# A change to a kernel

A Trainium2 kernel in raw Bass. Each change is traced through the code before it is run; then its result is given, and at the end why.

## The reference

~~~python
import jax, jax.numpy as jnp
from jax import lax
import numpy as np
D_MODEL = 1024
BATCH = 1
SEQ = 1024
DEPTH = 1
RET_HEADS = 4
RET_DK = 128
RET_DV = 256
RET_CHUNK = 128
RET_QK = RET_HEADS * RET_DK
RET_V = RET_HEADS * RET_DV
ROPE_BASE = 10000.0
CONV_WIDTH = 1024
CONV_K = 3
IN_SPLITS = (RET_QK, RET_QK, RET_V, RET_V, CONV_WIDTH, CONV_WIDTH, CONV_WIDTH, D_MODEL, D_MODEL)
IN_WIDTH = 2 * RET_QK + 2 * RET_V + 3 * CONV_WIDTH + 2 * D_MODEL
PEER_HEADS = 8
PEER_NKEYS = 128
PEER_NEXPERTS = PEER_NKEYS * PEER_NKEYS
PEER_QDIM = 256
PEER_HALF = PEER_QDIM // 2
PEER_TOPK = 16
PEER_TOK_BLOCK = 128
PLE_DIM = 256
EPS = 1e-6
kernel_name = "hybrid_retention_shortconv_peer_block"
def rms_norm(x, g):
    xf = x.astype(jnp.float32)
    y = xf * lax.rsqrt(jnp.mean(xf * xf, axis=-1, keepdims=True) + EPS)
    return (y * g.astype(jnp.float32)).astype(x.dtype)
def rotary(x):
    s, half = x.shape[1], x.shape[-1] // 2
    inv = ROPE_BASE ** (-jnp.arange(half, dtype=jnp.float32) / half)
    ang = jnp.arange(s, dtype=jnp.float32)[:, None] * inv[None, :]
    cos = jnp.cos(ang)[None, :, None, :]
    sin = jnp.sin(ang)[None, :, None, :]
    x1, x2 = x[..., :half], x[..., half:]
    out = jnp.concatenate([x1 * cos - x2 * sin, x1 * sin + x2 * cos], axis=-1)
    return out.astype(x.dtype)
def chunkwise_retention(q, k, v):
    b, s, h, dk = q.shape
    dv = v.shape[-1]
    c = RET_CHUNK
    n = s // c
    log_gamma = jnp.log1p(-(2.0 ** (-5.0 - jnp.arange(h, dtype=jnp.float32))))
    pos = jnp.arange(c, dtype=jnp.float32)
    diff = pos[:, None] - pos[None, :]
    causal = diff >= 0
    decay = jnp.where(causal[None], jnp.exp(log_gamma[:, None, None] * jnp.where(causal, diff, 0.0)[None]), 0.0)
    xi = jnp.exp(log_gamma[:, None] * (pos[None, :] + 1.0))
    zeta = jnp.exp(log_gamma[:, None] * (c - 1.0 - pos[None, :]))
    chunk_decay = jnp.exp(log_gamma * c)
    qc = q.reshape(b, n, c, h, dk)
    kc = k.reshape(b, n, c, h, dk)
    vc = v.reshape(b, n, c, h, dv)
    scores = jnp.einsum('bnihd,bnjhd->bnhij', qc, kc).astype(jnp.float32) * decay[None, None]
    intra = jnp.einsum('bnhij,bnjhe->bnihe', scores, vc.astype(jnp.float32))
    kv = jnp.einsum('bnjhd,hj,bnjhe->bnhde', kc.astype(jnp.float32), zeta, vc.astype(jnp.float32))
    def step(state, kv_n):
        return state * chunk_decay[None, :, None, None] + kv_n, state
    init = jnp.zeros((b, h, dk, dv), jnp.float32)
    _, prev = lax.scan(step, init, jnp.moveaxis(kv, 1, 0))
    prev = jnp.moveaxis(prev, 0, 1)
    cross = jnp.einsum('bnihd,hi,bnhde->bnihe', qc.astype(jnp.float32), xi, prev)
    return (intra + cross).reshape(b, s, h, dv)
def head_group_norm(y):
    mu = jnp.mean(y, axis=-1, keepdims=True)
    yc = y - mu
    return yc * lax.rsqrt(jnp.mean(yc * yc, axis=-1, keepdims=True) + EPS)
def causal_short_conv(z, w, bias):
    width = z.shape[-1]
    y = lax.conv_general_dilated(z, w[:, None, :].astype(z.dtype), window_strides=(1,),
                                 padding=[(CONV_K - 1, 0)],
                                 dimension_numbers=('NWC', 'WIO', 'NWC'),
                                 feature_group_count=width)
    return y + bias.astype(z.dtype)
def peer_ffn(a, w_q, k1, k2, u, v):
    b, s, d = a.shape
    t = b * s
    af = a.reshape(t, d)
    q = (af @ w_q).reshape(t, PEER_HEADS, 2, PEER_HALF)
    s1 = jnp.einsum('thd,hnd->thn', q[:, :, 0], k1).astype(jnp.float32)
    s2 = jnp.einsum('thd,hnd->thn', q[:, :, 1], k2).astype(jnp.float32)
    v1, i1 = lax.top_k(s1, PEER_TOPK)
    v2, i2 = lax.top_k(s2, PEER_TOPK)
    cand_s = (v1[..., :, None] + v2[..., None, :]).reshape(t, PEER_HEADS, PEER_TOPK * PEER_TOPK)
    cand_i = (i1[..., :, None] * PEER_NKEYS + i2[..., None, :]).reshape(t, PEER_HEADS, PEER_TOPK * PEER_TOPK)
    top_s, top_pos = lax.top_k(cand_s, PEER_TOPK)
    idx = jnp.take_along_axis(cand_i, top_pos, axis=-1)
    gate = jax.nn.softmax(top_s, axis=-1)
    n_sel = PEER_HEADS * PEER_TOPK
    nb = t // PEER_TOK_BLOCK
    idx = idx.reshape(nb, PEER_TOK_BLOCK, n_sel)
    gate = gate.reshape(nb, PEER_TOK_BLOCK, n_sel)
    xb_all = af.reshape(nb, PEER_TOK_BLOCK, d)
    def block(args):
        xb, ib, gb = args
        ue = jnp.take(u, ib, axis=0)
        act = jax.nn.gelu(jnp.einsum('td,ted->te', xb, ue).astype(jnp.float32), approximate=False)
        ve = jnp.take(v, ib, axis=0)
        return jnp.einsum('te,ted->td', (gb * act).astype(xb.dtype), ve)
    out = lax.map(block, (xb_all, idx, gate))
    return out.reshape(b, s, d)
def setup_inputs(seed: int = 0) -> dict:
    key = jax.random.key(seed)
    ks = jax.random.split(key, 24)
    f32 = jnp.float32
    nrm = lambda k, shape, scale: jax.random.normal(k, shape, f32) * scale
    return {
        "x": nrm(ks[0], (BATCH, SEQ, D_MODEL), 1.0),
        "p": nrm(ks[1], (DEPTH, BATCH, SEQ, PLE_DIM), 1.0),
        "g_mix": 1.0 + nrm(ks[2], (DEPTH, D_MODEL), 0.01),
        "w_in": nrm(ks[3], (DEPTH, D_MODEL, IN_WIDTH), D_MODEL ** -0.5),
        "conv_w": nrm(ks[4], (DEPTH, CONV_K, CONV_WIDTH), CONV_K ** -0.5),
        "conv_b": nrm(ks[5], (DEPTH, CONV_WIDTH), 0.01),
        "w_ret_up": nrm(ks[6], (DEPTH, RET_V, D_MODEL), RET_V ** -0.5),
        "w_conv_up": nrm(ks[7], (DEPTH, CONV_WIDTH, D_MODEL), CONV_WIDTH ** -0.5),
        "w_out": nrm(ks[8], (DEPTH, D_MODEL, D_MODEL), D_MODEL ** -0.5),
        "g_ffn": 1.0 + nrm(ks[9], (DEPTH, D_MODEL), 0.01),
        "w_peer_q": nrm(ks[10], (DEPTH, D_MODEL, PEER_HEADS * PEER_QDIM), D_MODEL ** -0.5),
        "peer_k1": nrm(ks[11], (DEPTH, PEER_HEADS, PEER_NKEYS, PEER_HALF), PEER_HALF ** -0.5),
        "peer_k2": nrm(ks[12], (DEPTH, PEER_HEADS, PEER_NKEYS, PEER_HALF), PEER_HALF ** -0.5),
        "peer_u": nrm(ks[13], (DEPTH, PEER_NEXPERTS, D_MODEL), D_MODEL ** -0.5),
        "peer_v": nrm(ks[14], (DEPTH, PEER_NEXPERTS, D_MODEL), 0.5),
        "g_ple": 1.0 + nrm(ks[15], (DEPTH, D_MODEL), 0.01),
        "w_ple_proj": nrm(ks[16], (DEPTH, PLE_DIM, D_MODEL), PLE_DIM ** -0.5),
        "w_ple_gate": nrm(ks[17], (DEPTH, D_MODEL, D_MODEL), D_MODEL ** -0.5),
        "g_final": 1.0 + nrm(ks[18], (D_MODEL,), 0.01),
    }
def reference(x, p, g_mix, w_in, conv_w, conv_b, w_ret_up, w_conv_up, w_out, g_ffn,
              w_peer_q, peer_k1, peer_k2, peer_u, peer_v, g_ple, w_ple_proj, w_ple_gate, g_final):
    b, s, d = x.shape
    offsets = np.cumsum(IN_SPLITS)[:-1].tolist()
    h = x
    for i in range(DEPTH):
        a = rms_norm(h, g_mix[i])
        proj = a @ w_in[i]
        q, k, v, g_ret, cb, cc, ch, gate_r, gate_c = jnp.split(proj, offsets, axis=-1)
        q = rotary(q.reshape(b, s, RET_HEADS, RET_DK))
        k = rotary(k.reshape(b, s, RET_HEADS, RET_DK)) * (RET_DK ** -0.5)
        v = v.reshape(b, s, RET_HEADS, RET_DV)
        ret = head_group_norm(chunkwise_retention(q, k, v)).reshape(b, s, RET_V)
        ret = (jax.nn.silu(g_ret.astype(jnp.float32)) * ret).astype(x.dtype)
        y_ret = ret @ w_ret_up[i]
        z = causal_short_conv(cc * ch, conv_w[i], conv_b[i])
        y_conv = (cb * z) @ w_conv_up[i]
        merged = jax.nn.sigmoid(gate_r) * y_ret + jax.nn.sigmoid(gate_c) * y_conv
        h = h + merged @ w_out[i]
        h = h + peer_ffn(rms_norm(h, g_ffn[i]), w_peer_q[i], peer_k1[i], peer_k2[i], peer_u[i], peer_v[i])
        ple = p[i] @ w_ple_proj[i]
        h = h + jax.nn.sigmoid(rms_norm(h, g_ple[i]) @ w_ple_gate[i]) * ple
    return rms_norm(h, g_final)
_drawn_inputs = setup_inputs
def setup_inputs(seed=0):
    import zlib
    import numpy as np
    out = dict(_drawn_inputs(seed))
    spreads = {}
    factors = {'conv_b': 3.753, 'g_ffn': 2.716, 'g_ple': 8.0, 'g_final': 5.812}
    for name, (base, spread) in spreads.items():
        noise = np.random.default_rng([zlib.crc32(name.encode()), seed]).standard_normal(out[name].shape)
        drawn = base * np.exp(spread * noise) if base else spread * noise
        out[name] = __import__('jax').numpy.asarray(drawn.astype(out[name].dtype))
    for name, factor in factors.items():
        out[name] = (out[name] * factor).astype(out[name].dtype)
    return out
~~~

## The kernel

This version passes the check below. Parts that the changes do not touch are left out, as marked.

~~~python
import collections
from contextlib import ExitStack
import numpy as np
import concourse.bass as bass
from concourse import mybir
F32 = mybir.dt.float32
F32R = mybir.dt.float32r
BF16 = mybir.dt.bfloat16
U32 = mybir.dt.uint32
ALU = mybir.AluOpType
ACT = mybir.ActivationFunctionType
AX_X = mybir.AxisListType.X
P = 128
D = 1024
T = 1024
DC = D // P
HALF = 512
HEADS, DK, DV = 4, 128, 256
# ... lines 19 to 23 left out
EPS = 1e-6
# ... lines 25 to 42 left out
NS = 3
TS = NS * P
TDN = T - TS
# ... lines 46 to 57 left out
WIDTH = (TS, TDN)
START = (0, TS)
CHUNKS = (TS // CHUNK, TDN // CHUNK)
# ... lines 61 to 90 left out
    homes, before, turn, last, used = [], [], [], {}, collections.Counter()
# ... lines 92 to 105 left out
class Scratch:
    def __init__(self, uses, filled, before):
        self.uses, self.filled0, self.before = uses, filled, before
    def at(self, name):
        return [n for n, _ in self.uses].index(name)
    def slot(self, name):
        return self.uses[self.at(name)][1]
    def filled(self, name):
        return self.filled0 + self.at(name) + 1
# ... lines 115 to 117 left out
    def drained(self, name):
        return self.free(name) + 1
# ... lines 120 to 132 left out
class Steps:
    def __init__(self, eng, sem):
        self.eng, self.sem, self.n, self.k = eng, sem, 0, 0
    def mark(self, ins):
        ins.then_inc(self.sem, 1)
        self.n, self.k = self.n + 1, self.k + 1
# ... lines 139 to 141 left out
    def enter(self, i, per):
        saved = (self.n, self.k)
        self.n, self.k = self.n + i * per, 0
        return saved, per
# ... lines 146 to 149 left out
def build(nc, x_t, p_t, stream, u_rows, v_rows, key_t, gains, conv_c, rope, head_c, shape_c, out_t,
          score_d, act_d, gate_d, res_d):
    with ExitStack() as ctx:
        def sem(name):
            return ctx.enter_context(nc.semaphore(name))
# ... lines 155 to 179 left out
        eps_t = lay("eps_t", [P, 1], F32)
# ... lines 181 to 189 left out
        for ps in range(2):
# ... lines 191 to 199 left out
        nt0, rowb, sg, pbuf, z = [], [], [], [], []
# ... lines 201 to 217 left out
        for ps in range(2):
# ... lines 219 to 281 left out
        actb = nc.alloc_sbuf_tensor_at("actb", [P, 2, TDN], F32, offset=set2 + 56 * 1024)
        v_hi, v_lo, h_hi, h_lo, h32 = [], [], [], [], []
        for u in range(2):
# ... lines 285 to 287 left out
            h_hi.append(lay(f"h_hi{u}", [P, EG, TDN], F32R))
            h_lo.append(lay(f"h_lo{u}", [P, EG, TDN], F32R))
            h32.append(nc.alloc_sbuf_tensor_at(f"h32_{u}", [P, EG, TDN], F32,
# ... lines 291 to 294 left out
        p_raw = lay("p_raw", [P, 2, T], F32)
        lay = region(set1)
        ple = lay("ple", [P, DC, T], F32)
        p_hi = lay("p_hi", [P, 2, T], F32R)
        p_lo = lay("p_lo", [P, 2, T], F32R)
        fg = lay("fg", [P, 2, T], F32)
        lay = region(set2)
        b_hi = lay("b_hi", [P, DC, T], F32R)
        b_lo = lay("b_lo", [P, DC, T], F32R)
        main = [psum("main0"), psum("main1")]
        scr = [psum("scr0"), psum("scr1")]
        def cols(t, ps):
            return t[:, 0:TS] if ps == 0 else t[:, :].rearrange("p (a n) -> p a n", a=2)[:, :, 0:HD]
# ... lines 308 to 329 left out
        scr_filled = sem("scr_filled")
        scr_drained = [sem("scr_drained0"), sem("scr_drained1")]
        consts_in = sem("consts_in")
        rope_in = [sem("rope_in0"), sem("rope_in1")]
        stat_filled = sem("stat_filled")
        stat_drained = sem("stat_drained")
        x_in = [[sem(f"x_in{ps}_{c}") for c in range(DC)] for ps in range(2)]
        ones_set = sem("ones_set")
        sq_done = sem("sq_done")
        sq_added = sem("sq_added")
        std_done = sem("std_done")
        row_made = sem("row_made")
        row_hi = sem("row_hi")
        row_lo = sem("row_lo")
        norm_lo = [sem("norm_lo_dve"), sem("norm_lo_pool")]
        dve_step = sem("dve_step")
        headc_in = sem("headc_in")
        kq_ready = sem("kq_ready")
        qxi_ready = sem("qxi_ready")
        states_ready = sem("states_ready")
        ysum_ready = sem("ysum_ready")
        centered = sem("centered")
        ysq_ready = sem("ysq_ready")
        ysqsum_ready = sem("ysqsum_ready")
        gstd_done = sem("gstd_done")
        ret_ready = sem("ret_ready")
        sig_ready = sem("sig_ready")
        merged_done = sem("merged_done")
        z_ready = sem("z_ready")
        z_hi = sem("z_hi")
        z_used = sem("z_used")
# ... lines 361 to 456 left out
        def _(pool):
# ... lines 458 to 470 left out
            def odd_rows(norm, first, dst_lo, dst_hi, src):
                for c in range(1, DC, 2):
                    pool.wait_ge(row_hi, first + c + 1)
# ... lines 474 to 543 left out
        def _(pe):
            def tile_mm(tile, use, s, rhs_hi, rhs_lo, ready=None, norm=None, amid=None, parts=FULL):
                pe.wait_ge(tile_split, tile + 1)
                pe.wait_ge(main_drained[s], use + 1)
                for c in range(DC):
                    if ready is not None:
                        pe.wait_ge(row_lo, ready + c + 1)
                    if norm is not None:
                        pe.wait_ge(norm_lo[c % 2], 4 * norm + c // 2 + 1)
# ... lines 553 to 562 left out
            def fill(m, name):
                pe.wait_ge(scr_drained[m.slot(name)], m.free(name))
# ... lines 565 to 570 left out
            def column_mean(m, name, ones, src, w):
                mean_into(fill(m, name), ones, src, w).then_inc(scr_filled, 1)
            def norm_mean(norm, ps, slot):
                pe.wait_ge(sq_added, DC * (norm + 1))
                mean_into(scr[slot], ones_d, nt2[ps], (TS, TDN, T)[ps]).then_inc(stat_filled, 1)
            for q in (main_drained[0], main_drained[1], scr_drained[0], scr_drained[1]):
# ... lines 577 to 581 left out
            def out_part(m, h, ps, e):
                slot = fill(m, f"o{e}")
# ... lines 584 to 591 left out
                last.then_inc(scr_filled, 1)
            def to_tokens(m, ps, name, src):
                slot = fill(m, name)
                for n in range(CHUNKS[ps]):
                    last = pe.transpose(slot[:, n * P:(n + 1) * P], src[:, n * P:(n + 1) * P], ident[:, :])
                last.then_inc(scr_filled, 1)
            def head(h, ps, first=False):
                m = retention_scratch(h, ps)
                tile, use, heads = 2 * S1 * ps + 6 * h, S1 * ps + 3 * h, HEADS * ps + h
                at, hi, lo = PARTS[ps], a_hi[ps], a_lo[ps]
                tile_mm(tile, use, 0, hi, lo, norm=2 * ps if first else None, parts=at)
                if not first:
                    pe.wait_ge(states_ready, heads)
                    pe.wait_ge(scr_drained[0], m.free("o0"))
# ... lines 606 to 610 left out
                if not first:
                    pe.wait_ge(ysum_ready, heads)
                    column_mean(m, "mean", ones_v, nt2[ps], WIDTH[ps])
                pe.wait_ge(kq_ready, 2 * heads + 1)
                to_tokens(m, ps, "kT", kT[ps])
                pe.wait_ge(kq_ready, 2 * heads + 2)
                slot = fill(m, "scores")
# ... lines 618 to 620 left out
                last.then_inc(scr_filled, 1)
                tile_mm(tile + 3, use + 1, 1, hi, lo, parts=at)
                if not first:
                    pe.wait_ge(ysqsum_ready, heads)
# ... lines 625 to 631 left out
                pe.wait_ge(scr_drained[1], m.drained("v1"))
                slot = fill(m, "kv")
# ... lines 634 to 636 left out
                last.then_inc(scr_filled, 1)
            def key_scores(h, s, ps):
                m = query_scratch(h, ps)
                pe.wait_ge(main_drained[s], S1 * ps + Q_PAIR + h + 2)
                slot = fill(m, f"s{s}")
# ... lines 642 to 644 left out
                last.then_inc(scr_filled, 1)
# ... lines 646 to 695 left out
            pe.wait_ge(scr_drained[1], SCRATCH_R[1] + 1)
            norm_mean(1, 0, 1)
            pe.wait_ge(scr_drained[0], SCRATCH_R[0] + 1)
            pe.wait_ge(stat_drained, 2)
# ... lines 700 to 714 left out
            pe.wait_ge(stat_drained, 3)
# ... lines 716 to 718 left out
            pe.wait_ge(stat_drained, 4)
# ... lines 720 to 724 left out
            def quarter(m, half, first=None):
                for w in range(2):
                    pe.wait_ge(oh_act, 2 * m + w + 1)
                    pe.wait_ge(gates_drained, 2 * m + w + 1)
                    if w == 0 and first is not None:
                        pe.wait_ge(sel_drained, first + 1)
# ... lines 731 to 742 left out
            pe.wait_ge(scr_drained[1], query_scratch(PH - 1, 1).drained("s1"))
# ... lines 744 to 760 left out
            def group(b, u):
                for dt in range(DC):
                    slot = main[dt % 2]
# ... lines 764 to 781 left out
            def turn_back(t, slot, src):
# ... lines 783 to 785 left out
                for c in range(DC):
                    last = pe.transpose(scr[slot][:, c * P:(c + 1) * P], src[:, c * P:(c + 1) * P], ident[:, :])
# ... lines 788 to 821 left out
            with pe.Fori(0, DC // 2) as i:
                for s in range(2):
                    tile_mm(F_TILE + 2 * i + s, F_MAIN + i, s, b_hi, b_lo, norm=4 if s == 0 else None)
            norm_mean(5, 2, 0)
        @block.scalar
        def _(act):
            def square(norm, c, ps, src):
                i = DC * norm + c
# ... lines 830 to 842 stand in the diff
                    act.copy(dst[:, c, :], rowb[ps][:, c % 4, :]).then_inc(row_hi, 1)
            def high_half(tile, pair, s):
                act.wait_ge(raw_in[s], 16 * pair + 16)
# ... lines 846 to 857 left out
                act.dma_start(headz[:, :], hc[:, 2 * CHUNK:2 * CHUNK + 2]).then_inc(headc_in, 16)
            act.wait_ge(ones_set, 3)
            for c in range(DC):
                act.wait_ge(x_in[0][c], 16)
                square(0, c, 0, res_row(c, 0))
            load_head(head_c[0])
            norm_std(0, 0, 0)
            hi_rows(a_hi[0], 0, 0)
            def ret_hi(cs, ps):
                for c in cs:
                    act.wait_ge(ret_ready, 8 * ps + 2 * (c // 2) + 3)
                    act.copy(mix_hi[ps][:, c, :], res_row(c, ps)).then_inc(row_hi, 1)
            def head(h, ps, first=False, last=False):
                m = retention_scratch(h, ps)
                tile, heads, w = 2 * S1 * ps + 6 * h, HEADS * ps + h, WIDTH[ps]
                if not first:
                    for e in range(2):
                        act.wait_ge(scr_filled, m.filled(f"o{e}"))
                        act.wait_ge(ret_ready, 2 * heads - 1)
                        act.copy(y[ps][:, e, :], scr[e][:, 0:w]).then_inc(scr_drained[e], 1)
                if last:
                    ret_hi(range(0, 3), ps)
                if not last:
                    if not first:
                        act.wait_ge(states_ready, heads)
# ... lines 883 to 885 left out
                if not first:
                    for e in range(2):
                        act.wait_ge(centered, 2 * heads - 1 + e)
                        act.activation(sqb[ps][:, e, :], y[ps][:, e, :], ACT.Square).then_inc(ysq_ready, 1)
                if last:
                    ret_hi(range(3, 4), ps)
                if not last:
                    act.wait_ge(scr_filled, m.filled("kT"))
                    act.wait_ge(headc_in, 32 * heads + 32)
                    act.activation(ktok[ps][:, :, :].rearrange("p n k -> p (n k)"), scr[1][:, 0:w], ACT.Copy,
# ... lines 896 to 902 stand in the diff
                        .then_inc(scr_drained[0], 1)
                    act.wait_ge(tile_done, tile + 4)
                    act.copy(alike(vrow[ps][:, :], ps), cols(main[1], ps)).then_inc(main_drained[1], 1)
                    act.wait_ge(tile_done, tile + 5)
                    if not first:
                        act.wait_ge(ret_ready, 2 * heads + 1)
                    act.activation(alike(g[ps][:, 0, :], ps), cols(main[0], ps), ACT.Sigmoid).then_inc(sig_ready, 1)
                    act.wait_ge(scr_filled, m.filled("v1"))
                    act.copy(vtok[ps][:, :, P:DV], scr[1][:, 0:w].rearrange("p (n k) -> p n k", n=CHUNKS[ps])) \
                        .then_inc(scr_drained[1], 1)
                    act.wait_ge(tile_done, tile + 6)
                    act.activation(alike(g[ps][:, 1, :], ps), cols(main[1], ps), ACT.Sigmoid).then_inc(sig_ready, 1)
            def mixers(ps, after_heads):
                base = S1 * ps
                head(0, ps, first=True)
# ... lines 918 to 931 left out
                done = 3 * DC * ps
                if ps == 0:
                    with act.Fori(0, DC) as n:
                        gate(2 * (base + M1_PAIR + n), done + n + 1)
                else:
                    for n in range(DC):
                        gate(2 * (base + M1_PAIR + n), done + n + 1)
# ... lines 939 to 942 left out
                        if n == 2:
                            for t in range(NS):
                                act.wait_ge(tops_ready, t + 1)
                                act.activation(s_top[:, t, :, :], s_top[:, t, :, :], ACT.Exp).then_inc(exp_done, 1)
                with act.Fori(0, DC // 2) as i:
                    for k in range(2):
                        pair = base + C_PAIR + 3 * i + (3 * k) // 2
                        act.wait_ge(tile_done, 2 * pair + k + 1)
                        act.wait_ge(merged_done, done + DC + 2 * i + k + 1)
# ... lines 952 to 957 left out
                with act.Fori(0, DC) as n:
                    gate(2 * (base + M2_PAIR + n), done + 2 * DC + n + 1)
# ... lines 960 to 962 left out
                for c in range(DC):
                    act.wait_ge(merged_done, done + 2 * DC + c + 2)
# ... lines 965 to 969 left out
                norm = 1 + 2 * ps
                with act.Fori(0, DC // 2) as i:
                    for s in range(2):
                        if ps:
                            after(base + O_PAIR + i, s)
                        act.wait_ge(main_drained[s], base + O_PAIR + i + 2)
                        act.wait_ge(sq_added, DC * norm + 2 * i + s - 1)
                        act.activation(sqb[ps][:, s, :], res_row(2 * i + s, ps), ACT.Square).then_inc(sq_done, 1)
                norm_std(norm, ps, 1)
                act.dma_start(keys[ps][:, :, :], key_t).then_inc(keys_in, 16)
                hi_rows(mix_hi[ps], norm, ps)
            def query(h, s, ps):
                act.wait_ge(tile_done, 2 * (S1 * ps + Q_PAIR + h) + s + 1)
                act.copy(alike(qrow[ps][:, s, :], ps), cols(main[s], ps)).then_inc(main_drained[s], 1)
# ... lines 984 to 987 left out
            for cs in (slice(0, 2), slice(2, DC)):
                act.dma_start(kept[:, cs, :], res[:, cs, 0:TS]).then_inc(res_st[cs.start // 2], 16)
            act.wait_ge(row_turned, DC)
            for t, slot in ((2, main[0]), (0, scr[0]), (1, scr[1])):
                act.copy(atok[t][:, :], slot[:, :]).then_inc(atok_saved, 1)
            act.wait_ge(res_st[0], 16)
            def scores_in(h, s):
                m = query_scratch(h, 0)
                act.wait_ge(scr_filled, m.filled(f"s{s}"))
                act.copy(sc[:, :, 2 * h + s, :], scr[1][:, 0:TS].rearrange("p (t n) -> p t n", t=NS)) \
                    .then_inc(sc_in, 1)
                act.wait_ge(sc_in, 2 * h + s + 1)
                act.sem_inc(scr_drained[1], 1)
# ... lines 1001 to 1005 left out
            for h in range(1, PH):
# ... lines 1007 to 1012 left out
                query(h, 1, 0)
                scores_in(h, 0)
                if h == STAT_TURN + 1:
                    act.wait_ge(states_ready, HEADS)
                    load_head(head_c[0])
                    norm_std(2, 1, 0)
                if h > STAT_TURN + 1:
                    for c in range(4 * (h - STAT_TURN - 2), min(DC, 4 * (h - STAT_TURN - 1))):
                        act.wait_ge(row_made, 2 * DC + c + 1)
                        act.copy(a_hi[1][:, c, :], rowb[1][:, c % 4, :]).then_inc(row_hi, 1)
            scores_in(PH - 1, 1)
            def tokens_up():
                m = retention_scratch(HEADS, 1)
                act.wait_ge(scr_drained[0], m.drained("mean"))
                act.wait_ge(scr_drained[1], m.drained("var"))
                act.copy(scr[1][:, :], atok[0][:, :]).then_inc(atok_in, 1)
                act.copy(scr[0][:, :], atok[1][:, :]).then_inc(atok_in, 1)
            mixers(1, tokens_up)
            def scores_out(h, s):
                m = query_scratch(h, 1)
                act.wait_ge(scr_filled, m.filled(f"s{s}"))
# ... lines 1034 to 1036 left out
                act.copy(stage[:, s, :], scr[1][:, 0:TDN]).then_inc(scr_drained[1], 1)
                act.wait_ge(scr_drained[1], m.drained(f"s{s}"))
# ... lines 1039 to 1049 left out
            def softmax(n, values):
                act.wait_ge(tops_ready, n + 1)
                act.activation(values[:, :, :], values[:, :, :], ACT.Exp).then_inc(exp_done, 1)
# ... lines 1053 to 1066 left out
            def weigh_hots(m):
                j, q = divmod(m, 16)
                for w in range(2):
                    act.wait_ge(hot_made, 2 * m + w + 1)
                    for k in range(4):
                        col = 8 * q + 4 * w + k
                        key = hot_key(2 * m + w, 0, k)
                        ins = act.activation(key, key, ACT.Copy, scale=packed[j % 2][:, 2, col:col + 1])
# ... lines 1075 to 1108 left out
            for e in range(NE):
# ... lines 1110 to 1117 left out
                if 0 <= j < ND:
                    if k in QUARTERS:
                        gates_out(16 * j + QUARTERS.index(k))
                    if k + 1 in QUARTERS:
                        q = QUARTERS.index(k + 1)
                        weigh_hots(16 * j + q)
                        if 16 * j + q == swap_at:
                            act.wait_ge(dot_done, 2 * P)
                            act.copy(scr[0][:, :], atok[2][:, :]).then_inc(atok_in, 1)
# ... lines 1127 to 1151 left out
            act.dma_start(res[:, :, 0:TS], kept).then_inc(res_in, 16)
# ... lines 1153 to 1155 left out
            for b in range(NGRP - 1):
                act.wait_ge(b_filled, DC * b + 8)
                if b == 5:
                    act.wait_ge(dot_done, UDOTS + P)
                    act.copy(out0[:, :], scr[0][:, :]).then_inc(s_out, 1)
                if b == TURN_AT - 1:
                    act.wait_ge(dot_done, UDOTS + 2 * P)
                    act.copy(rows[13][:, :], scr[1][:, :]).then_inc(s_out, 1)
# ... lines 1164 to 1173 left out
            act.copy(rows[9][:, :], scr[0][:, :]).then_inc(s_out, 1)
# ... lines 1175 to 1187 left out
            act.wait_ge(s_added, NS)
            for c in range(DC):
                act.wait_ge(b_drained, DC * (NGRP - 1) + c + 3)
                square(4, c, 2, res[:, c, :])
            ple_out(0)
            ple_out(1)
            norm_std(4, 2, 0)
            for n in range(2, 4):
                ple_out(n)
            for c in range(DC):
                act.wait_ge(row_made, 4 * DC + c + 1)
                act.copy(b_hi[:, c, :], rowb[2][:, c % 4, :]).then_inc(row_hi, 1)
                if c % 2:
                    ple_out(4 + c // 2)
            with act.Fori(0, DC // 2) as i:
                for s in range(2):
                    act.wait_ge(tile_done, F_TILE + 2 * i + s + 1)
                    act.wait_ge(f_added, 2 * i + s + 1)
                    act.activation(fg[:, s, :], main[s][:, :], ACT.Sigmoid).then_inc(main_drained[s], 1)
                    act.wait_ge(f_added, 2 * i + s + 3)
                    act.wait_ge(sq_added, 5 * DC + 2 * i + s - 1)
                    act.activation(sqb[2][:, s, :], res[:, bass.ds(2 * i + s, 1), :].rearrange("p a t -> p (a t)"),
                                   ACT.Square).then_inc(sq_done, 1)
            norm_std(5, 2, 0)
# ... lines 1212 to 1217 stand in the diff
                if c == 0:
                    dve.tensor_copy(nt2[ps][:, :], sqb[ps][:, 0, :]).then_inc(sq_added, 1)
                else:
                    dve.wait_ge(sq_added, i)
# ... lines 1222 to 1237 stand in the diff
                        dve.wait_ge(norm_lo[c % 2], 4 * norm + c // 2 - 1)
                        if norm == 1:
                            dve.wait_ge(row_turned, c - 3)
                    dve.scalar_tensor_tensor(rowb[ps][:, c % 4, :], res_row(c, ps), gain[:, which, c:c + 1],
                                             nt0[ps][:, :], ALU.mult, ALU.mult).then_inc(row_made, 1)
                row(0)
                row(1)
                for c in range(0, DC, 2):
                    if c + 2 < DC:
                        row(c + 2)
                    dve.wait_ge(row_hi, first + c + 1)
# ... lines 1249 to 1253 left out
                dve.wait_ge(norm_lo[0], 4 * norm + 4)
                dve.wait_ge(norm_lo[1], 4 * norm + 4)
            dve.memset(ones_d[:, :], 1.0 / D).then_inc(ones_set, 1)
            dve.memset(ones_v[:, :], 1.0 / DV).then_inc(ones_set, 1)
            dve.memset(eps_t[:, :], EPS).then_inc(ones_set, 1)
# ... lines 1259 to 1262 left out
            for c in range(DC):
                add_square(0, c, 0)
# ... lines 1265 to 1272 stand in the diff
                    steps.mark(dve.max(v[:, s, 0:8], src[s]))
                yield
                settled()
                for s in range(2):
                    steps.mark(dve.max_index(index(s, 0), v[:, s, 0:8], src[s]))
                    steps.mark(dve.match_replace(rest[:, s, :], v[:, s, 0:8], src[s], LOWEST))
                yield
                settled()
                for s in range(2):
                    steps.mark(dve.max(v[:, s, 8:16], rest[:, s, :]))
                yield
                settled()
                for s in range(2):
                    steps.mark(dve.max_index(index(s, 8), v[:, s, 8:16], rest[:, s, :]))
                steps.mark(dve.tensor_tensor(pairs[:, :, :], v[:, 0, :].unsqueeze(2).to_broadcast([P, TOPK, TOPK]),
                                             v[:, 1, :].unsqueeze(1).to_broadcast([P, TOPK, TOPK]), ALU.add))
                flat = pairs[:, :, :].rearrange("p a b -> p (a b)")
                yield
                settled()
                steps.mark(dve.max(value(0), flat))
                yield
                settled()
                steps.mark(dve.max_index(index(2, 0), value(0), flat))
                steps.mark(dve.match_replace(pairs_left[:, :], value(0), flat, LOWEST))
                yield
                settled()
                steps.mark(dve.max(value(8), pairs_left[:, :]))
                yield
                settled()
                steps.mark(dve.max_index(index(2, 8), value(8), pairs_left[:, :]))
# ... lines 1303 to 1316 left out
            def pick_begin(values, sums):
                settled()
# ... lines 1319 to 1322 left out
            def pick_places(ix, at):
                settled()
                places = ix[:, :, 2 * TOPK:3 * TOPK]
                steps.mark(dve.tensor_scalar(at[0][:, :, :], places, 4, None, ALU.logical_shift_right))
                steps.mark(dve.tensor_scalar(at[1][:, :, :], places, TOPK - 1, None, ALU.bitwise_and))
            def pick_key(ix, at, same, dst, which, between=lambda: None):
                heads = ix.shape[1]
# ... lines 1330 to 1364 left out
            def dot(left_to_do=1):
                for _ in range(left_to_do):
# ... lines 1367 to 1392 left out
                    else:
                        dve.wait_ge(dot_done, k)
                        dve.scalar_tensor_tensor(acc[:, :], got[:, :], s_dot[:, t, n:n + 1], acc[:, :],
                                                 ALU.mult, ALU.add).then_inc(dot_done, 1)
# ... lines 1397 to 1402 left out
            def rotary(ps, dst, s):
                w = alike(swapped[ps][:, :], ps)
                steps.mark(dve.tensor_tensor(alike(dst[:, :], ps), cols(main[s], ps), alike(cos[ps][:, :], ps), ALU.mult))
                steps.mark(dve.tensor_copy(w[0:64], cols(main[s], ps)[64:128]))
                dve.tensor_copy(w[64:128], cols(main[s], ps)[0:64]).then_inc(main_drained[s], 1)
            def rotary_end(ps, dst):
                steps.then(dve.tensor_tensor(swapped[ps][:, :], swapped[ps][:, :], sin[ps][:, :], ALU.mult))
                dve.tensor_tensor(dst[:, :], dst[:, :], swapped[ps][:, :], ALU.add).then_inc(kq_ready, 1)
            def lo_of(ps, first, dst_lo, dst_hi, cs=range(DC)):
                for c in cs:
                    dve.wait_ge(row_hi, 4 * DC * ps + first + c + 1)
                    dve.tensor_tensor(dst_lo[:, c, :], res_row(c, ps), dst_hi[:, c, :].bitcast(F32), ALU.subtract) \
                        .then_inc(row_lo, 1)
            def head(h, ps, first=False, last=False):
                m = retention_scratch(h, ps)
                heads, n_ch, w = HEADS * ps + h, CHUNKS[ps], WIDTH[ps]
                tile, use = 2 * S1 * ps + 6 * h, S1 * ps + 3 * h
                if not last:
                    for s, dst in ((0, kT[ps]), (1, qT[ps])):
                        dve.wait_ge(tile_done, tile + s + 1)
                        if s and not first:
                            dve.wait_ge(scr_filled, m.filled("o1"))
                        if not (first and s == 0):
                            dve.wait_ge(kq_ready, 2 * heads + s)
                        rotary(ps, dst, s)
                        settled()
# ... lines 1429 to 1432 left out
                if not first:
                    for e in range(2):
                        dve.wait_ge(scr_drained[e], m.drained(f"o{e}"))
                    dve.tensor_tensor(nt2[ps][:, :], y[ps][:, 0, :], y[ps][:, 1, :], ALU.add).then_inc(ysum_ready, 1)
                    dve.wait_ge(scr_filled, m.filled("mean"))
                    for e in range(2):
                        dve.tensor_tensor(y[ps][:, e, :], y[ps][:, e, :], scr[0][:, 0:w], ALU.subtract) \
                            .then_inc(centered, 1)
                    dve.wait_ge(centered, 2 * heads)
                    dve.sem_inc(scr_drained[0], 1)
                if last:
                    lo_of(ps, DC, mix_lo[ps], mix_hi[ps], range(0, 1))
                if not last:
                    dve.wait_ge(scr_filled, m.filled("scores"))
                    dve.wait_ge(headc_in, 32 * heads + 32)
                    dve.tensor_tensor(sdec[ps][:, :, :], scr[0][:, 0:w].rearrange("p (n i) -> p n i", n=n_ch),
                                      headc[:, 0:CHUNK].unsqueeze(1).to_broadcast([P, n_ch, CHUNK]),
                                      ALU.mult).then_inc(scr_drained[0], 1)
                    q3 = qT[ps][:, :].rearrange("p (n i) -> p n i", n=n_ch)
                    dve.wait_ge(kq_ready, 2 * heads + 2)
                    dve.tensor_tensor(q3, q3, xi.unsqueeze(1).to_broadcast([P, n_ch, CHUNK]), ALU.mult) \
                        .then_inc(qxi_ready, 1)
                if not first:
                    dve.wait_ge(ysq_ready, 2 * heads)
                    dve.tensor_tensor(nt2[ps][:, :], sqb[ps][:, 0, :], sqb[ps][:, 1, :], ALU.add) \
# ... lines 1458 to 1464 stand in the diff
                    for e in range(2):
                        dve.tensor_tensor(res_row(2 * (h - 1) + e, ps), y[ps][:, e, :], g[ps][:, e, :], ALU.mult) \
                            .then_inc(ret_ready, 1)
                if not last:
                    for e in range(2):
                        if ps:
                            rank_some((21 if first else 7, 8)[e])
                        dve.wait_ge(sig_ready, 2 * heads + e + 1)
                        dve.tensor_tensor(alike(g[ps][:, e, :], ps), alike(g[ps][:, e, :], ps), cols(main[e], ps),
                                          ALU.mult).then_inc(main_drained[e], 1)
                    dve.wait_ge(scr_filled, m.filled("kv"))
                    for n in range(3 + ps):
                        kv = scr[0][:, n * DV:(n + 1) * DV]
# ... lines 1478 to 1481 left out
                        else:
                            ins = dve.scalar_tensor_tensor(dst, state[ps][:, n - 1, :] if n else held, headz[:, 1:2],
                                                           kv, ALU.mult, ALU.add)
                        if n == 2 + ps:
                            ins.then_inc(scr_drained[0], 1)
                            dve.wait_ge(scr_drained[0], m.drained("kv"))
# ... lines 1488 to 1492 left out
            def mixers(ps, spare):
                base = S1 * ps
                dve.wait_ge(rope_in[ps], 32)
# ... lines 1496 to 1502 stand in the diff
                    for h in range(1, HEADS):
                        head(h, ps)
# ... lines 1505 to 1507 left out
                def gated(n):
# ... lines 1509 to 1512 left out
                    dve.tensor_tensor(alike(res_row(n, ps), ps), cols(main[1], ps), alike(sg[ps][:, :], ps),
                                      ALU.mult).then_inc(main_drained[1], 1)
# ... lines 1515 to 1517 left out
                def conv(i):
                    for k in range(2):
# ... lines 1520 to 1532 left out
                        dve.tensor_tensor(alike(pb[:, 2:WIDTH[ps] + 2], ps), cols(main[s_ch], ps),
                                          alike(sg[ps][:, :], ps), ALU.mult).then_inc(main_drained[s_ch], 1)
# ... lines 1535 to 1540 left out
                        steps.then(dve.tensor_scalar(zs[:, :], pb[:, 2:w + 2], c_of(2), c_of(3), ALU.mult, ALU.add))
                        steps.then(dve.scalar_tensor_tensor(zs[:, :], pb[:, 1:w + 1], c_of(1), zs[:, :],
                                                            ALU.mult, ALU.add))
                        steps.then(dve.scalar_tensor_tensor(zs[:, :], pb[:, 0:w], c_of(0), zs[:, :],
                                                            ALU.mult, ALU.add))
                        spare(2 * C_PAIR + 6 * i + 3 * k + 1)
                        dve.wait_ge(tile_done, 2 * pair_cb + s_cb + 1)
                        dve.tensor_tensor(alike(zs[:, :], ps), cols(main[s_cb], ps), alike(zs[:, :], ps), ALU.mult) \
# ... lines 1549 to 1569 left out
                def add_out(i):
                    norm = 1 + 2 * ps
                    for s in range(2):
# ... lines 1573 to 1579 left out
                        dve.tensor_tensor(nt2[ps][:, :], nt2[ps][:, :], sqb[ps][:, s, :], ALU.add).then_inc(sq_added, 1)
                        if not isinstance(i, int) or 2 * i + s < DC - 1:
                            spare(2 * (O_PAIR + i) + s)
                if ps == 0:
# ... lines 1584 to 1587 left out
                    with dve.Fori(0, DC // 2) as i:
                        inside = steps.enter(i, 2 * 4)
                        conv(i)
                        steps.leave(inside, DC // 2)
                    with dve.Fori(0, DC - 1) as n:
                        inside = steps.enter(n, 1)
# ... lines 1594 to 1622 left out
                norm = 1 + 2 * ps
# ... lines 1624 to 1634 left out
            def rank_first(h):
                m = query_scratch(h, 1)
                dve.wait_ge(scr_drained[1], m.drained("s1"))
# ... lines 1638 to 1731 left out
            def weigh(b, k):
# ... lines 1733 to 1738 left out
                dve.tensor_tensor(h3, h3, gates[:, :, k, :], ALU.mult).then_inc(h32_ready, 1)
# ... lines 1740 to 1785 left out
            with dve.Fori(0, DC // 2) as i:
                inside = steps.enter(i, 2)
                for s in range(2):
# ... lines 1789 to 1792 left out
                    dve.tensor_tensor(r, r, fg[:, s, :], ALU.add).then_inc(f_added, 1)
                    dve.wait_ge(sq_done, 5 * DC + 2 * i + s + 1)
                    dve.wait_ge(sq_added, 5 * DC + 2 * i + s)
                    dve.tensor_tensor(nt2[2][:, :], nt2[2][:, :], sqb[2][:, s, :], ALU.add).then_inc(sq_added, 1)
                steps.leave(inside, DC // 2)
            norm_rstd(5, 2, 0)
            for c in range(DC):
                dve.scalar_tensor_tensor(res[:, c, :], res[:, c, :], gain[:, 3, c:c + 1], nt0[2][:, :],
                                         ALU.mult, ALU.mult).then_inc(out_ready, 1)
# ... lines 1802 to 1804 left out
def shape_constants():
# ... lines 1806 to 1811 left out
    scale = f(DK) ** f(-0.5)
# ... lines 1813 to 1824 left out
def kernel(x, p, g_mix, w_in, conv_w, conv_b, w_ret_up, w_conv_up, w_out, g_ffn, w_peer_q, peer_k1,
# ... lines 1826 to 1864 left out
    ins = [nc.dram_tensor(k, v.shape, F32, kind="ExternalInput").ap() for k, v in arrays.items()]
# ... lines 1866 to 1873 left out
~~~

## The check

Each version is built for the chip and then run in the instruction-level simulator with its race detector on. The run must end, and the outputs must be finite and agree with the reference within bounds. A version can fail by a data race, a semaphore race, a deadlock, NaN or inf, wrong values, a read of memory that it has not written, or a refusal by the build. The simulator fills memory that was never written with NaN and refuses most reads of bytes that still belong to an earlier tile.

## Change 1, to the kernel above

~~~diff
--- before.py
+++ after.py
@@ -830,13 +830,11 @@
                 if i > 1:
                     act.wait_ge(sq_added, i - 1)
                 act.activation(sqb[ps][:, c % 2, :], src, ACT.Square).then_inc(sq_done, 1)
-            def rough_rstd(ps, slot, done, count):
-                act.activation(nt0[ps][:, :], slot[:, 0:(TS, TDN, T)[ps]], ACT.Ln, bias=eps_t[:, 0:1]).then_inc(done, 1)
-                act.wait_ge(done, count + 1)
-                act.activation(nt0[ps][:, :], nt0[ps][:, :], ACT.Exp, scale=-0.5).then_inc(done, 1)
+            def rough_std(ps, slot, done):
+                act.activation(nt0[ps][:, :], slot[:, 0:(TS, TDN, T)[ps]], ACT.Sqrt, bias=eps_t[:, 0:1]).then_inc(done, 1)
             def norm_std(norm, ps, slot):
                 act.wait_ge(stat_filled, norm + 1)
-                rough_rstd(ps, scr[slot], std_done, 2 * norm)
+                rough_std(ps, scr[slot], std_done)
             def hi_rows(dst, norm, ps):
                 for c in range(DC):
                     act.wait_ge(row_made, norm * DC + c + 1)
@@ -896,7 +894,7 @@
                                    scale=headz[:, 0:1]).then_inc(scr_drained[1], 1)
                 if not first:
                     act.wait_ge(scr_filled, m.filled("var"))
-                    rough_rstd(ps, scr[1], gstd_done, 2 * (heads - 1))
+                    rough_std(ps, scr[1], gstd_done)
                 if not last:
                     act.wait_ge(scr_filled, m.filled("v0"))
                     act.copy(vtok[ps][:, :, 0:P], scr[0][:, 0:w].rearrange("p (n k) -> p n k", n=CHUNKS[ps])) \
@@ -1212,6 +1210,8 @@
         @block.vector
         def _(dve):
             steps = Steps(dve, dve_step)
+            def settled():
+                dve.wait_ge(dve_step, steps.n)
             def add_square(norm, c, ps):
                 i = DC * norm + c
                 dve.wait_ge(sq_done, i + 1)
@@ -1222,16 +1222,17 @@
                     dve.tensor_tensor(nt2[ps][:, :], nt2[ps][:, :], sqb[ps][:, c % 2, :], ALU.add).then_inc(sq_added, 1)
             def newton(ps, slot, rough, rough_done, drained, value):
                 n0, n1, n2 = nt0[ps][:, :], nt1[ps][:, :], nt2[ps][:, :]
-                dve.wait_ge(rough, rough_done - 1)
+                dve.wait_ge(rough, rough_done)
+                steps.mark(dve.reciprocal(n0, n0))
                 dve.tensor_scalar(n1, slot[:, 0:(TS, TDN, T)[ps]], -0.5, -0.5 * EPS, ALU.mult, ALU.add) \
                     .then_inc(drained, 1)
-                dve.wait_ge(rough, rough_done)
+                settled()
                 steps.then(dve.tensor_tensor(n2, n0, n0, ALU.mult))
                 dve.wait_ge(drained, value)
                 steps.then(dve.tensor_tensor(n2, n2, n1, ALU.mult))
                 steps.then(dve.scalar_tensor_tensor(n0, n2, 1.5, n0, ALU.add, ALU.mult))
             def norm_rstd(norm, ps, slot):
-                newton(ps, scr[slot], std_done, 2 * norm + 2, stat_drained, norm + 1)
+                newton(ps, scr[slot], std_done, norm + 1, stat_drained, norm + 1)
             def norm_rows(norm, ps, first, which, dst_lo, dst_hi, spare=lambda: None):
                 def row(c):
                     if c >= 4:
@@ -1265,8 +1266,6 @@
             norm_rstd(0, 0, 0)
             dve.wait_ge(consts_in, 16 * 4)
             norm_rows(0, 0, 0, 0, a_lo[0], a_hi[0])
-            def settled():
-                dve.wait_ge(dve_step, steps.n)
             def rank(src, v, rest, pairs, pairs_left, index, value):
                 settled()
                 for s in range(2):
@@ -1458,7 +1457,7 @@
                         .then_inc(ysqsum_ready, 1)
                     if last:
                         lo_of(ps, DC, mix_lo[ps], mix_hi[ps], range(1, 4))
-                    newton(ps, scr[1], gstd_done, 2 * heads, scr_drained[1], m.drained("var"))
+                    newton(ps, scr[1], gstd_done, heads, scr_drained[1], m.drained("var"))
                     for e in range(2):
                         steps.mark(dve.tensor_tensor(y[ps][:, e, :], y[ps][:, e, :], nt0[ps][:, :], ALU.mult))
                     settled()
@@ -1496,7 +1495,7 @@
                 head(0, ps, first=True)
                 if ps == 0:
                     with dve.Fori(1, HEADS) as h:
-                        inside = steps.enter(h - 1, 6 + 3 + 2 + 2)
+                        inside = steps.enter(h - 1, 6 + 4 + 2 + 2)
                         head(h, ps)
                         steps.leave(inside, HEADS - 1)
                 else:
~~~

### Trace

1. The diff, hunk by hunk.
- ACT: `rough_rstd` (Ln into `nt0`, self-wait, Exp in place, two increments) becomes `rough_std` (one Sqrt from PSUM `slot` into `nt0`, one increment). `norm_std` drops its count argument.
- ACT `head`: the "var" call uses `rough_std(ps, scr[1], gstd_done)`.
- DVE: `settled` is defined at the top of the block.
- `newton`: waits for `rough_done` at once, marks an in-place `reciprocal(n0, n0)`, and puts `settled()` where the second wait stood. `norm_rstd` passes `norm + 1`.
- The old `settled` definition goes.
- `head` passes `heads` for `2 * heads`.
- The loop stride `6 + 3 + 2 + 2` becomes `6 + 4 + 2 + 2`.

2. `std_done` counts. Each `norm_std(norm, …)` adds 1. The printed ACT order is norm 0, norm 1 (in `mixers(0)`, `1 + 2 * ps`), norm 2 (in the `h == STAT_TURN + 1` branch), norm 3 (`mixers(1)`), norm 4, norm 5. After norm k the value is k+1, and DVE waits `norm + 1`: 1 at norm 0, 4 at norm 3, 6 at norm 5. No later increment can meet an earlier wait first, since ACT issues them in norm order and each is gated by `stat_filled, norm + 1`. No printed line other than these uses `std_done`.

3. `gstd_done` counts. ACT runs the "var" branch for `not first`, that is h = 1..4 of each pass, the last call included. With `heads = HEADS * ps + h`, ps 0 gives heads 1..4, with values 1..4. Pass 1 has h = 1..4, heads 5..8, values 5..8. DVE waits `heads`: 1 at the first, 5 at the first of pass 1, 8 at the end. The old count `2 * (heads - 1)` shows one call per heads value. Inside the DVE loop `heads` is an expression of the loop variable, as other waits there already are. The counts agree.

4. Does dropping the ACT self-wait leave a hazard? It ordered Ln's write of `nt0` before Exp's read. Both went; the single Sqrt reads PSUM and `eps_t` and writes `nt0`. `eps_t` is set under `ones_set`, and ACT waits `ones_set, 3` at its start. The write to `nt0` occupies the place of Ln's write, so it meets the same earlier readers: for heads, `nt0` is read by the two `y * nt0` multiplies, followed by `settled()` and the `ret_ready` increments. ACT's next `copy(y…)` waits `ret_ready, 2 * heads - 1`, which comes after that `settled()`. That closes the write-after-read for the heads.

5. For norms 0 to 4, readers of `nt0` are the `row` instructions, each adding to `row_made`; `hi_rows` waits `row_made, norm * DC + c + 1` for all c before ACT moves on, and norm 4 has the printed wait `row_made, 4 * DC + c + 1`. Norm 5's Sqrt on `nt0[2]` follows all eight. Norm 2's rows are read in waits up to `2 * DC + c + 1` before pass 1's heads. That order stands.

6. `newton` in detail, first call (norm 0). DVE waits `std_done >= 1`: the Sqrt has completed, since an increment attached to an engine instruction fires on completion. `reciprocal` then reads and rewrites `n0`, with `steps.n` 0 to 1. The `tensor_scalar` reads `slot` and writes `n1`, touching neither operand of the reciprocal. `settled()` waits `dve_step >= 1`. Only then does `n0 * n0` read `n0`. The Trainium skill's VectorE page warns that the drain does not make a same-engine read-after-write safe without a semaphore; `settled()` supplies the wait.

7. Is `n1` complete before `n2 * n1`? `dve.wait_ge(drained, value)` still stands between, with value `norm + 1` or `m.drained("var")`, unchanged. `n2` is written by `n0 * n0` under `steps.then`. The body of `then` is left out, but `rotary_end` and the convolution chain use it for dependent operations in sequence. Could `n2` (`nt2`) still be read by the PE mean? The Sqrt waits for `stat_filled` or `scr_filled`, which the mean increments, and DVE waits for the Sqrt.

8. PSUM banks. Previously DVE read `slot` after Ln ended; now after Sqrt ended, through `rough_done`. ACT and DVE never overlap on that bank here. A later ACT read of `scr[1]` waits `m.filled("v1")`; PE `fill` waits on `scr_drained`, whose increment for "var" comes from the DVE read, by which time ACT has finished. The slots of norms 1 to 3 release through `stat_drained` the same way.

9. `settled` scope. `newton` is first called by `norm_rstd(0, 0, 0)`, ahead of the old definition. The new definition sits right after `steps`, so the name is bound. Its body is identical, so `rank`, `pick_begin` and others see the same function.

10. Stride of the `Fori(1, HEADS)`. Marks per trip: `rotary` two marks twice = 4, `rotary_end` one each = 2, together 6. `newton`: reciprocal plus three `then` = 4. `y * nt0`: 2. The final 2 lie in the state update, whose lines are partly left out and unchanged. Sum 14, matching 6+4+2+2. Trip h=1 starts at saved n, h=2 at n+14, h=3 at n+28; `leave` takes three trips. The stride did not stay at 13. The `last` head and pass 1's heads are unrolled, and `norm_rstd` calls stand outside the printed loops.

11. Values. Sqrt gives sqrt(v+eps), reciprocal gives the rough rstd. Then n1 = -0.5(v+eps), n2 = n0²·n1, n0 = (n2+1.5)·n0: one Newton step. The skill gives Sqrt a loose budget of 65536 ULP but measures 58; a relative error of 1e-5 squares to about 1e-10, under fp32 rounding. v+eps > 0, so no NaN or division by zero arises.

12. Legality. The skill names VectorE's reciprocal followed or preceded by Sqrt as the way round `Rsqrt`; no known-bad function is used. In-place fp32 on SBUF is one input at one start. Sqrt brings another table set; that costs loads, not results. Deadlock: DVE now waits earlier for what ACT issues without needing DVE in between, as Sqrt depends only on the mean. No cycle forms.

13. Weighing. No fault was found. The riskiest new access is the in-place reciprocal of `n0` feeding `n0 * n0`; `settled()` closes it, and the stride of 14 keeps it right in the loop. Left-out lines (`Steps.then`, the state-update marks) leave a small doubt. The forecast is a pass.

Verdict before the run: it passes the check (chance of passing: 92 in 100).

### Result

The version passed the check. It also gave the right result on a Trainium2 chip.

## Why change 1 passed

A near version produced NaN or inf:

~~~text
NonfiniteError: rowb0_72 has 41216 nonfinite elements, 83.85416666666666%
~~~

From that version to this one (the hunks that bear on the fault; 8 others are left out):

~~~diff
--- before.py
+++ after.py
@@ -829,4 +831,9 @@
                     act.wait_ge(sq_added, i - 1)
                 act.activation(sqb[ps][:, c % 2, :], src, ACT.Square).then_inc(sq_done, 1)
+            def rough_std(ps, slot, done):
+                act.activation(nt0[ps][:, :], slot[:, 0:(TS, TDN, T)[ps]], ACT.Sqrt, bias=eps_t[:, 0:1]).then_inc(done, 1)
+            def norm_std(norm, ps, slot):
+                act.wait_ge(stat_filled, norm + 1)
+                rough_std(ps, scr[slot], std_done)
             def hi_rows(dst, norm, ps):
                 for c in range(DC):
@@ -885,4 +893,7 @@
                     act.activation(ktok[ps][:, :, :].rearrange("p n k -> p (n k)"), scr[1][:, 0:w], ACT.Copy,
                                    scale=headz[:, 0:1]).then_inc(scr_drained[1], 1)
+                if not first:
+                    act.wait_ge(scr_filled, m.filled("var"))
+                    rough_std(ps, scr[1], gstd_done)
                 if not last:
                     act.wait_ge(scr_filled, m.filled("v0"))
@@ -963,4 +974,5 @@
                         act.wait_ge(sq_added, DC * norm + 2 * i + s - 1)
                         act.activation(sqb[ps][:, s, :], res_row(2 * i + s, ps), ACT.Square).then_inc(sq_done, 1)
+                norm_std(norm, ps, 1)
                 act.dma_start(keys[ps][:, :, :], key_t).then_inc(keys_in, 16)
                 hi_rows(mix_hi[ps], norm, ps)
@@ -1206,10 +1221,10 @@
                     dve.wait_ge(sq_added, i)
                     dve.tensor_tensor(nt2[ps][:, :], nt2[ps][:, :], sqb[ps][:, c % 2, :], ALU.add).then_inc(sq_added, 1)
-            def newton(ps, slot, filled, count, drained, value):
+            def newton(ps, slot, rough, rough_done, drained, value):
                 n0, n1, n2 = nt0[ps][:, :], nt1[ps][:, :], nt2[ps][:, :]
-                mean = slot[:, 0:(TS, TDN, T)[ps]]
-                dve.wait_ge(filled, count)
-                steps.mark(dve.tensor_scalar(n0, mean, EPS, -0.5, ALU.add, ALU.max))
-                dve.tensor_scalar(n1, mean, -0.5, -0.5 * EPS, ALU.mult, ALU.add).then_inc(drained, 1)
+                dve.wait_ge(rough, rough_done)
+                steps.mark(dve.reciprocal(n0, n0))
+                dve.tensor_scalar(n1, slot[:, 0:(TS, TDN, T)[ps]], -0.5, -0.5 * EPS, ALU.mult, ALU.add) \
+                    .then_inc(drained, 1)
                 settled()
                 steps.then(dve.tensor_tensor(n2, n0, n0, ALU.mult))
~~~

One Newton step cannot find a reciprocal root by itself; `newton` needs a close seed. With `n1` equal to -0.5(v+eps), the last line forms n0(1.5 - 0.5(v+eps)n0²), which refines n0 only if it already lies near (v+eps)^-0.5. Here `ACT.Sqrt` followed by `dve.reciprocal(n0, n0)` supplies that seed. `dve.wait_ge(rough, rough_done)` orders the reciprocal after the Sqrt, and `settled()` orders `n0 * n0` after the reciprocal.

The near version seeds with `dve.tensor_scalar(n0, mean, EPS, -0.5, ALU.add, ALU.max)`. Its second operation takes a maximum with -0.5, so for a non-negative mean it leaves v+eps itself. The step then yields about 1.5v - 0.5v⁴: harmless near v = 1, a large negative multiplier for large v. The same function serves the head variance and the norms, so oversized values feed later stages.

The message names `rowb0_72`: 41216 of 49152 elements, which is 322 of 384 columns on 128 partitions. `rowb` holds the product of the residual row, the gain and `nt0`; `sqb`, `nt1` and `nt2` are slices of it too. Likely this is norm 1, after the heads and mixers have amplified the error; the message does not name the norm. The deciding rule comes from the code's arithmetic.

The trace in hindsight. The forecast was right. Steps 6, 10 and 11 decided it: the waited reciprocal, the stride 6 + 4 + 2 + 2 = 14, and the seed's arithmetic. Step 11 is where the near version's fault would have shown.

One step is false. Step 12: "names VectorE's reciprocal followed or preceded by Sqrt"; the ScalarE page gives only the reciprocal followed by a `Sqrt` ACTIVATE. Step 11's arithmetic carries the reversed order instead.

The counts for `std_done` (1 to 6) and `gstd_done` (1 to 8) recount correctly. Step 7 rested on the left-out body of `Steps.then`; step 6, for the starting `steps.n` of 0, on left-out lines before the first `norm_rstd`; step 10 on that same body, which it counts as one mark a call, and on the left-out final two marks. The pass settles these for the checker, and the chip result was right too.

To carry over. When a change replaces the seed of a one-step Newton reciprocal root, work out the seed's value from its ALU operations, then check the wait between the seed's last write and its first read, and the marks per loop trip.
